# A change to a kernel

A Trainium2 kernel in raw Bass. Each change is traced through the code before it is run; then its result is given, and at the end why.

## The inputs

From the reference program:

~~~python
D_MODEL = 2048
BATCH = 1
SEQ = 256
DEPTH = 1
D_RNN = 2048
N_RNN_BLOCKS = 8
RNN_BLOCK = D_RNN // N_RNN_BLOCKS
CONV_WIDTH = 4
LRU_C = 8.0
N_Q_HEADS = 32
N_KV_HEADS = 4
HEAD_DIM = 64
Q_GROUP = N_Q_HEADS // N_KV_HEADS
WINDOW = 128
ATTN_BLOCK = 128
ROPE_THETA = 10000.0
D_FF = 4 * D_MODEL
RMS_EPS = 1e-6
NEG_INF = -1e30
IN_SPLITS = (D_RNN, D_RNN, N_Q_HEADS * HEAD_DIM, N_KV_HEADS * HEAD_DIM, N_KV_HEADS * HEAD_DIM, D_MODEL, D_MODEL)
IN_OFFSETS = tuple(int(o) for o in np.cumsum(IN_SPLITS)[:-1])
D_IN = int(sum(IN_SPLITS))
ATT_HEADS = 8
ATT_QK_DIM = 64
ATT_V_DIM = 2 * ATT_QK_DIM
D_ATT = ATT_HEADS * ATT_V_DIM
D_ATT_QK = ATT_HEADS * 2 * ATT_QK_DIM
Q_BLOCK = 128
D_SSM = D_MODEL // 2
SSM_GROUP = 16
SSM_GROUPS = D_SSM // SSM_GROUP
SSM_STATE = 64
DT_MIN = 1e-3
DT_MAX = 1e-1
IN_SIZES = (D_ATT_QK, D_ATT_QK, D_ATT, D_ATT, D_SSM, D_SSM, D_MODEL, D_MODEL)
N_IN = sum(IN_SIZES)
_drawn_inputs = setup_inputs
def setup_inputs(seed=0):
    out = dict(first_inputs(seed))
    for name, value in second_inputs(seed + 1).items():
        if name != "x":
            out[name + "_2"] = value
    return out
def setup_inputs(seed=0):
    import zlib
    import numpy as np
    out = dict(_drawn_inputs(seed))
    spreads = {}
    factors = {'b_rg_a': 8.0,
     'b_rg_x': 8.0,
     'attn_sinks': 3.726,
     'ln_gain_2': 8.0,
     'q_norm_gain_2': 8.0,
     'k_norm_gain_2': 8.0,
     'lambda_q1_2': 8.0,
     'lambda_k1_2': 8.0,
     'lambda_q2_2': 64.0,
     'lambda_k2_2': 64.0,
     'subln_gain_2': 64.0,
     'ssm_lambda_re_2': 64.0,
     'ssm_lambda_im_2': 64.0,
     'ssm_log_dt_2': 64.0,
     'ssm_b_re_2': 64.0,
     'ssm_b_im_2': 64.0,
     'ssm_c_re_2': 64.0,
     'ssm_c_im_2': 64.0,
     'ssm_d_2': 7.525,
     'w_glu_2': 3.001,
     'b_glu_2': 64.0}
    for name, (base, spread) in spreads.items():
        noise = np.random.default_rng([zlib.crc32(name.encode()), seed]).standard_normal(out[name].shape)
        drawn = base * np.exp(spread * noise) if base else spread * noise
        out[name] = __import__('jax').numpy.asarray(drawn.astype(out[name].dtype))
    for name, factor in factors.items():
        out[name] = (out[name] * factor).astype(out[name].dtype)
    return out
~~~

## The kernel

This version passes the check below. Parts that the changes do not touch are left out, as marked.

~~~python
from contextlib import ExitStack, contextmanager
import numpy as np
import concourse.bass as bass
from concourse import mybir
P = 128
F32 = mybir.dt.float32
F32R = mybir.dt.float32r
I32 = mybir.dt.int32
ALU = mybir.AluOpType
ACT = mybir.ActivationFunctionType
AX = mybir.AxisListType
ds = bass.ds
SEQ, D, DFF = 256, 2048, 8192
TT = SEQ // P
KT = D // P
NC = 512
QPC = NC // P
RING = 4
LEAD = RING - 1
NH = D // NC
# ... lines 21 to 30 left out
class Chain:
    def __init__(self, eng, sem):
        self.eng, self.sem, self.base, self.n, self.at, self.per = eng, sem, 0, 0, None, 0
# ... lines 34 to 37 left out
    def wait(self):
        value = self.base + self.n
        self.eng.wait_ge(self.sem, value if self.at is None else self.at * self.per + value)
# ... lines 41 to 44 left out
    def loop(self, i, times, per):
        assert self.at is None
        self.base += self.n
        self.at, self.per, self.n = i, per, 0
        yield
        assert self.n == per, f"the body adds {self.n}"
        self.base += per * times
        self.at, self.n = None, 0
# ... lines 53 to 56 left out
    at, out = 0, {}
# ... lines 58 to 64 left out
def griffin_block_then_ssm_block(nc, a, inv_freq, out):
    with ExitStack() as ctx:
# ... lines 67 to 74 left out
        def sem(name):
            return ctx.enter_context(nc.semaphore(name))
# ... lines 77 to 79 left out
        h_hi = sb("h_hi", [P, KT, SEQ], F32R)
        h_lo = sb("h_lo", [P, KT, SEQ], F32R)
        slab_dg, slab_dgr = two_views("slab_dg", [P, 2 * KT, SEQ])
        slab_d, slab_g = slab_dg[:, 0:KT, :], slab_dg[:, KT:2 * KT, :]
# ... lines 84 to 89 left out
        tmp = sb("tmp", [P, TT, NC])
# ... lines 91 to 122 left out
        acc = [ps(f"acc{n}", [P, 2 * NC]) for n in range(2)]
        tps = ps("tps", [P, 2 * NC])
        sides = ps("sides", [P, 2 * NC])
        side = [sides[:, n * NC:(n + 1) * NC] for n in range(2)]
        raw_landed = [sem(f"raw_landed{s}") for s in range(RING)]
        acc_free = [sem(f"acc_free{n}") for n in range(2)]
        hi_ready, lo_ready, pe_used = sem("hi_ready"), sem("lo_ready"), sem("pe_used")
        stg_ready, tps_ready, tps_hi = sem("stg_ready"), sem("tps_ready"), sem("tps_hi")
# ... lines 131 to 136 stand in the diff
        out_landed = sem("out_landed")
        x_landed = [sem(f"x_landed{c}") for c in range(NH)]
        gain_landed = sem("gain_landed")
        rows_landed = [sem(f"rows_landed{n}") for n in range(2)]
        ident_ready, pt_ready, cols_ready = sem("ident_ready"), sem("pt_ready"), sem("cols_ready")
# ... lines 142 to 146 left out
        x_new, row_ready, row_copied = sem("x_new"), sem("row_ready"), sem("row_copied")
# ... lines 148 to 152 left out
        conv_ready, rg_done, w_ready = sem("conv_ready"), sem("rg_done"), sem("w_ready")
        xc_read, tap_ready = sem("xc_read"), sem("tap_ready")
# ... lines 155 to 191 left out
        S = KT // 2
        K8 = 8
        PAIR = S + K8 // 2
        U_KV, U_QX = 0, 1
# ... lines 196 to 211 left out
        T_K, T_QX = NH, NH + 1
# ... lines 213 to 254 left out
        def lin(i, stride, const):
            return const if i is None else i * stride + const
# ... lines 257 to 271 left out
        xr_c = i4
        yr_c = [k_t[:, :, :], xc4]
        turned4 = xc4
        rec4 = tmp[:, :, :].rearrange("p t (k c) -> p (t k) c", c=SEQ)
        a4 = tmp2[:, :, :].rearrange("p t (k c) -> p (t k) c", c=SEQ)
        rstd, half_rstd = small[:, 6:8], small[:, 10:12]
        row = t_low
        block = ctx.enter_context(nc.Block())
        def load_rows(eng, rows, tile, landed):
            at = sum(n for _, n in FIRST_ROWS[:1]) if rows is OTHER_ROWS else 0
            for name, n in rows:
                src = a[name]
                if name == "conv_w":
                    src = src[0].rearrange("w (r c) -> (w r) c", c=P)
                elif len(src.shape) == 3:
                    src = src[0].rearrange("(r g) s -> r (g s)", g=2)
                else:
                    src = src[0].rearrange("(r c) -> r c", c=P)
                eng.dma_start(stg[at:at + n, tile, 0:P], src).then_inc(landed, 16)
                at += n
        @block.sync
        def _(sp):
            x_in = a["x"][0].rearrange("(t p) d -> p t d", p=P)
            x_view = slab_i[:, :, :].rearrange("p (t k) c -> p t (k c)", t=TT)
            def load(weights, col, k0, g, s):
                if not isinstance(g, int) or g >= RING:
                    sp.wait_ge(lo_ready, g - LEAD)
                src = weights[k0 * P:(k0 + 2) * P, col]
                sp.dma_start(raw[:, s % RING, :, :], src.rearrange("(t p) n -> p t n", p=P)).then_inc(raw_landed[s % RING], 16)
            def unit(weights, col, g0, k_tiles=KT, k0=0):
                for s in range(k_tiles // 2):
                    load(weights, col, k0 + 2 * s, g0 + s, s)
# ... lines 304 to 361 left out
        def _(pool):
# ... lines 363 to 377 left out
            pool.dma_start(freq[:], inv_freq.rearrange("(o f) -> o f", o=1).broadcast_to([P, 32])).then_inc(side_landed, 16)
            pool.dma_start(sinks[:], a["attn_sinks"].broadcast_to([P, 32])).then_inc(side_landed, 16)
            pool.dma_start(small[:, 0:2].bitcast(I32), a["positions"][0].rearrange("(t p) -> p t", p=P),
                           allow_slow_non_contiguous=True).then_inc(side_landed, 16)
            pool.dma_start(keep[:, 0, :].bitcast(I32), a["positions"].broadcast_to([P, SEQ])).then_inc(side_landed, 16)
# ... lines 383 to 386 left out
            pool.dma_start(sub_gain[:], a["subln_gain_2"].broadcast_to([P, P])).then_inc(lam_landed, 16)
            pool.dma_start(s5p[:, 10:12, :].rearrange("p a t -> p (a t)"),
                           a["ssm_log_dt_2"].broadcast_to([P, 64])).then_inc(lam_landed, 16)
            for n, name in enumerate(("lambda_q1_2", "lambda_k1_2", "lambda_q2_2", "lambda_k2_2")):
                pool.dma_start(lam_rows[:, n, :], a[name].broadcast_to([P, 64])).then_inc(lam_landed, 16)
            def phase(f, j):
                pool.wait_ge(k_ready, lin(f, 8, j + 1))
                chain.mark(pool.tensor_tensor(turn_f, t_row, phi[:, 0, 0:1].broadcast_to([P, SEQ]), ALU.mult))
                chain.link(pool.tensor_tensor(t_low[:, :], t_row, phi[:, 1, 0:1].broadcast_to([P, SEQ]), ALU.mult))
# ... lines 396 to 403 left out
            for n in range(0, 5, 2):
                pool.wait_ge(ms_ready, n // 2 + 1)
                pool.tensor_tensor(small[:, 6:8], small[:, 4:6], neg_half[:, 0:2], ALU.pow).then_inc(rstd_ready, 1)
                if n == 0:
# ... lines 408 to 413 left out
                    def normalise(i, c, p):
                        pool.wait_ge(total_ready, lin(i, 4, 4 * c + p + 1))
                        for t, at in ((0, slice(0, P)), (1, slice(P, 3 * P))):
                            r_ = att[:, 2 * p:2 * p + 2, 10 + t:11 + t].broadcast_to([P, 2, at.stop - at.start])
# ... lines 418 to 421 left out
                    def conv_sum(c, k):
                        pool.wait_ge(tap_ready, 4 * c + 4 - k)
                        o = slab_d[:, c * QPC:(c + 1) * QPC, 3 - k:]
                        ins = pool.tensor_tensor(o, o, taps[k][:, :, 3 - k:], ALU.add)
                        if k:
                            chain.link(ins)
                        else:
                            ins.then_inc(conv_ready, 1)
                    pool.sem_inc(conv_ready, 1)
                    for c in range(NH):
                        normalise(None, c, 0)
                        normalise(None, c, 1)
                        normalise(None, c, 2)
                        normalise(None, c, 3)
                        for k in (2, 1, 0):
                            conv_sum(c, k)
                        if c == 0:
                            load_rg(0)
                    pool.wait_ge(conv_ready, NH + 1)
                    load_rg(1)
                    for c in range(2, NH):
                        pool.wait_ge(rg_done, c - 1)
                        load_rg(c)
                    pool.wait_ge(pe_used, U_OUT * S)
                    pool.dma_start(slab_f[:, 0:8, :].rearrange("p k c -> p (k c)"),
                                   a["norm_mix_post"].broadcast_to([P, D])).then_inc(mix_post_landed, 16)
# ... lines 448 to 457 left out
                    pool.dma_start(slab_f[:, 8:16, :].rearrange("p k c -> p (k c)"),
                                   a["norm_mlp_post"].broadcast_to([P, D])).then_inc(post_landed, 16)
                    chain.link(pool.iota(keep[:, 1, :].bitcast(I32), [[1, SEQ]], base=0, channel_multiplier=0))
                    pool.tensor_copy(keep[:, 0, :], keep[:, 1, :].bitcast(I32)).then_inc(t_ready, 1)
                if n == 2:
                    pool.wait_ge(t_ready, 1)
                    with pool.Fori(0, NH - 1) as f:
                        with chain.loop(f, NH - 1, 24):
# ... lines 466 to 480 left out
            def root_o(n):
                of = att2_of[n % 2]
                pool.wait_ge(o_ms, n + 1)
                chain.link(pool.tensor_tensor(of[:, 14:16], of[:, 14:16], neg_half[:, 0:2], ALU.pow))
                pool.tensor_tensor(of[:, 14:16], of[:, 14:16], of[:, 0:2], ALU.mult).then_inc(o_rstd, 1)
# ... lines 486 to 497 left out
        def tok(bank):
            return bank[:, :].rearrange("p (t n) -> p t n", t=TT)
        def feat(bank):
            return bank[:, :].rearrange("p (k c) -> p k c", c=SEQ)
        def x_bank(c, b):
            if c % 2 == 0:
                return tps[:, b * SEQ:(b + 1) * SEQ]
            return side[b // 2][:, b % 2 * SEQ:(b % 2 + 1) * SEQ]
        WARM = [22, 27]
# ... lines 507 to 513 stand in the diff
        HI_AT = LO_AT = 3
        def by_unit(places):
            tables_ = [{} for _ in range(11)]
            for at, hook in places:
                assert -S <= at < 10 * S
                tables_[at // S + 1].setdefault(at % S, []).append(hook)
            return tables_
        def placed(places, per_unit, units):
            tables = [{} for _ in range(units + 1)]
            for at, hook in places:
                n = min(at // per_unit, units)
                tables[n].setdefault(at - n * per_unit, []).append(hook)
            late = [f for at in sorted(tables[units]) for f in tables[units][at]]
            return tables[:units], late
        @block.scalar
        def _(act):
# ... lines 530 to 532 left out
            def split_hi(i, stride, const, j):
                act.wait_ge(raw_landed[j % RING], lin(i, stride // RING * 16, 16 * ((const + j) // RING + 1)))
                if i is not None or const + j >= RING:
                    act.wait_ge(pe_used, lin(i, stride, const + j - LEAD))
                nc.scalar.activation(w_hi[:, j % RING], raw[:, j % RING], ACT.Copy).then_inc(hi_ready, 1)
            def steps(i, stride, const, hooks=None, subgroups=S, start=0):
                for j in range(start, subgroups):
                    split_hi(i, stride, const, j + LEAD)
                    for f in (hooks or {}).get(j, []):
                        f()
            def unit_over(i, stride, const):
                act.wait_ge(pe_used, lin(i, stride, const + S))
            def turned_hi(dest, index, scale=1.0):
                act.wait_ge(blocks_turned, index)
                nc.scalar.activation(dest, turned4, ACT.Copy, scale=scale).then_inc(part_hi, 1)
            load_rows(act, FIRST_ROWS[:1], 0, gain_landed)
            load_rows(act, OTHER_ROWS, 0, rows_landed[0])
            def pt_copy_(n):
                act.wait_ge(pt_ready, n + 2)
                at = ((KT, P), (0, P))[n]
                nc.scalar.activation((pt1, pt2)[n][:, at[0]:at[1]], acc[1][:, (1 - n) * NC + at[0]:(1 - n) * NC + at[1]],
                                     ACT.Copy).then_inc(cols_ready, 1)
# ... lines 555 to 584 left out
            def rotary_sines():
                act.wait_ge(ang_ready, 1)
                nc.scalar.activation(sinb[:, :, :], pi2[:, 0, :], ACT.Sin)
                nc.scalar.activation(pi2[:, 1, :], pi2[:, 0, :], ACT.Sin, scale=0.5).then_inc(sin_ready, 1)
            def exponentials():
# ... lines 590 to 592 left out
                nc.scalar.activation(lru[:, 1, :], lru[:, 0, :], ACT.Exp, scale=-1.0).then_inc(e_lam_ready, 1)
            def row_copy(index):
                act.wait_ge(row_ready, index)
                nc.scalar.activation(row[:, :], side[0][:, 0:SEQ], ACT.Copy).then_inc(row_copied, 1)
            mix_gain = pt1[:, COL1["norm_mix_pre"]:COL1["norm_mix_pre"] + KT]
            act.wait_ge(pt_ready, 1)
            nc.scalar.activation(pt1[:, 0:KT], acc[1][:, 0:KT], ACT.Copy).then_inc(cols_ready, 1)
# ... lines 600 to 613 left out
            unit_over(None, 0, U_KV * S)
            act.wait_ge(rstd_ready, 1)
            for t in range(TT):
                ins = nc.scalar.activation(v_tok[:, t, :], tok(acc[0])[:, t, SEQ:2 * SEQ], ACT.Copy, scale=rstd[:, t:t + 1])
            ins.then_inc(v_ready, 1)
            def attention(i, c):
                def q_copy():
                    act.wait_ge(tps_ready, lin(i, 1, c + T_QX + 1))
                    settle()
                    nc.scalar.activation(k_c[:, :].unsqueeze(1), k_t[:, span(i, 1, c), :], ACT.Copy)
                    nc.scalar.activation(v_c, v_tok[:, :, span(i, 64, 64 * c, 64)], ACT.Copy)
                    nc.scalar.activation(q_c, feat(tps), ACT.Copy).then_inc(tps_free, 1)
                def exps(p):
                    act.wait_ge(neg_ready, lin(i, 4, 4 * c + p + 1))
                    settle()
                    for n in range(2):
                        h = 2 * p + n
                        sink = sinks[:, span(i, 8, 8 * c + h)]
                        nc.scalar.activation(att[:, h, 6:8], att[:, h, 2:4], ACT.Exp, bias=sink)
                        nc.scalar.activation(prob[p][:, n, 0:P], prob[p][:, n, 0:P], ACT.Exp, bias=att[:, h, 2:3],
                                             accum_out=att[:, h, 4:5])
                        ins = nc.scalar.activation(prob[p][:, n, P:], prob[p][:, n, P:], ACT.Exp, bias=att[:, h, 3:4],
                                                   accum_out=att[:, h, 5:6])
                    ins.then_inc(exp_ready, 1)
                def pt_copy(p):
                    act.wait_ge(pt_done, lin(i, 4, 4 * c + p + 1))
                    nc.scalar.activation(prob_t[p % 2], turned_p, ACT.Copy).then_inc(pt_copied, 1)
                def y_hi(p):
                    act.wait_ge(pv_done, lin(i, 4, 4 * c + p + 1))
# ... lines 643 to 652 stand in the diff
                            b = pt1[:, span(i, QPC, COL1["conv_b"] + QPC * c + m)]
                            ins = nc.scalar.activation(slab_d[:, span(i, QPC, QPC * c + m), :].rearrange("p o c -> p (o c)"),
                                                       xr_c[:, m, :], ACT.Identity, scale=w, bias=b)
# ... lines 656 to 676 stand in the diff
            def gates(c):
                act.wait_ge(rg_done, c + 1)
                if c:
                    act.wait_ge(y_ready, 2 * c)
                else:
                    act.wait_ge(conv_ready, NH + 1)
                for m in range(QPC):
                    nc.scalar.activation(r4[:, m, :], tps[:, m * SEQ:(m + 1) * SEQ], ACT.Tanh, scale=0.5,
                                         bias=half_b[:, c * QPC + m:c * QPC + m + 1])
                for m in range(QPC):
                    ins = nc.scalar.activation(i4[:, m, :], side[m // 2][:, m % 2 * SEQ:(m % 2 + 1) * SEQ], ACT.Tanh,
                                               scale=0.5, bias=half_b[:, KT + c * QPC + m:KT + c * QPC + m + 1])
                chain.mark(ins)
            def decays(c):
                chain.wait()
                act.wait_ge(lam_ready, 1)
                for m in range(QPC):
                    s2 = lru[:, 6, c * QPC + m:c * QPC + m + 1]
                    ins = nc.scalar.activation(rec4[:, m, :], r4[:, m, :], ACT.Exp, scale=s2, bias=s2)
                chain.link(ins)
                for m in range(QPC):
                    s2 = lru[:, 7, c * QPC + m:c * QPC + m + 1]
                    ins = nc.scalar.activation(r4[:, m, :], r4[:, m, :], ACT.Tanh, scale=s2, bias=s2)
# ... lines 700 to 712 left out
            for c in range(NH):
                u = U_YR + c
                steps(None, 0, u * S, beside_recurrence(c - 1) if c else beside_yr)
# ... lines 716 to 782 left out
            def mlp_units(f, b):
                def whole_turns(j):
# ... lines 785 to 789 left out
                    nc.scalar.activation(k_round, k_round, ACT.Copy, bias=-ROUND).then_inc(k_ready, 1)
                def halves(j):
# ... lines 792 to 796 left out
                    nc.scalar.activation(table[:, 0, :], sq5, ACT.Copy, scale=-2.0, bias=1.0).then_inc(half_ready, 1)
# ... lines 798 to 832 left out
            for t in range(TT):
                act.wait_ge(e_final, t + 1)
                nc.scalar.activation(tmp[:, t, :], e_tok[:, t, 3 * NC:], ACT.Square, accum_out=ssq[:, t, 3:4]).then_inc(sq_tile, 1)
# ... lines 836 to 852 left out
            def b_copy(c):
                act.wait_ge(b_turned, c + 1)
                nc.scalar.activation(b_t, tps[:, 0:2 * P].rearrange("p (n c) -> p n c", n=2), ACT.Copy).then_inc(b_copied, 1)
            def c_copy(c):
                act.wait_ge(c_turned, c + 1)
                nc.scalar.activation(c_t[:, 0, :], tps[:, 2 * P:3 * P], ACT.Copy)
                nc.scalar.activation(c_t[:, 1:3, :], tps[:, 2 * P:4 * P].rearrange("p (n c) -> p n c", n=2), ACT.Copy,
                                     scale=-1.0).then_inc(c_copied, 1)
            def gelu5(c):
                act.wait_ge(y5_read, c + 1)
                chain.link(nc.scalar.activation(u_feat[:, c, :], y5, ACT.Gelu_apprx_tanh))
                nc.scalar.activation(slab_fr[:, c, :], u_feat[:, c, :], ACT.Copy).then_inc(yg_ready, 1)
            def z_tanh_(c):
                act.wait_ge(acc_free[(U_ZS + c) % 2], (U_ZS + c) // 2 + 1)
                nc.scalar.activation(z_th, z_lin, ACT.Tanh, scale=0.5).then_inc(tanh_ready, 1)
# ... lines 868 to 876 left out
            for c in range(8):
# ... lines 878 to 884 left out
                for t in range(TT):
                    ins = nc.scalar.activation(dg_tok[:, t, c * NC:(c + 1) * NC], tok(acc[u % 2])[:, t, :], ACT.Copy,
                                               scale=rstd[:, t:t + 1])
# ... lines 888 to 893 left out
            for c in range(2):
# ... lines 895 to 898 left out
                for m in range(QPC):
                    ins = nc.scalar.activation(rec4[:, m, :], acc[(U_GLU + c) % 2][:, m * SEQ:(m + 1) * SEQ], ACT.Tanh,
                                               scale=0.5, bias=half_glu[:, c * QPC + m:c * QPC + m + 1])
                ins.then_inc(acc_free[(U_GLU + c) % 2], 1)
                act.wait_ge(glu_ready, c + 1)
                nc.scalar.activation(slab_fr[:, 8 + c * QPC:8 + (c + 1) * QPC, :], rec4, ACT.Copy).then_inc(glu_hi, 1)
            def qk_copy(i):
                act.wait_ge(qk_turned, i + 1)
                for n in range(2):
                    ins = nc.scalar.activation(qk_c[:, 2 * n:2 * n + 2, :], feat(tps)[:, 2 * n:2 * n + 2, :], ACT.Copy,
                                               scale=gains2[:, n:n + 1])
                ins.then_inc(qk_copied, 1)
            def exps2(n):
                of = att2_of[n % 2]
# ... lines 913 to 919 left out
            def w_copy(n):
                act.wait_ge(w2_turned, n + 1)
                nc.scalar.activation(w_t, tps[:, 0:3 * P], ACT.Copy).then_inc(w2_copied, 1)
            def o_squares(n):
                of = att2_of[n % 2]
# ... lines 925 to 934 left out
            def y2_high(i):
                act.wait_ge(y2_turned, i + 1)
                nc.scalar.activation(slab_fr[:, 2 * i:2 * i + 2, :], feat(tps)[:, 0:2, :], ACT.Copy).then_inc(y2_hi, 1)
# ... lines 938 to 945 left out
            for i in range(NH):
# ... lines 947 to 949 left out
                for t in range(TT):
                    ins = nc.scalar.activation(tmp[:, t, :], tok(acc[U_A % 2])[:, t, :], ACT.Tanh, scale=half_rstd[:, t:t + 1])
                ins.then_inc(acc_free[U_A % 2], 1)
                steps(None, 0, G_A + PAIR * i + S, beside[2 * i + 1], 4)
            def gate_unit(i, c, hooks=None):
                steps(i, PAIR, G_B + PAIR * c, hooks)
                act.wait_ge(pe_used, lin(i, PAIR, G_B + PAIR * c + S))
                if i is None and c == 0:
# ... lines 958 to 960 left out
                for t in range(TT):
                    ins = nc.scalar.activation(tmp[:, t, :], tok(acc[U_B % 2])[:, t, :], ACT.Tanh, scale=half_rstd[:, t:t + 1])
# ... lines 963 to 966 left out
            with act.Fori(0, NH - 1) as i:
# ... lines 968 to 974 left out
        def _(dve):
# ... lines 976 to 981 left out
            def steps(i, stride, const, hooks=None, subgroups=S, start=0, ahead=None):
                for j in range(start, subgroups):
                    for f in (ahead or {}).get(j, []):
                        f()
                    split_lo(i, stride, const, j + LEAD)
                    for f in (hooks or {}).get(j, []):
# ... lines 988 to 1002 stand in the diff
                for n, at in enumerate(TURN_AT):
                    hooks.setdefault(at, []).append(lambda n=n: two(n))
                return hooks
            def turned_lo(at, index, scale=1.0):
                dve.wait_ge(part_hi, index)
                V.scalar_tensor_tensor(slab_gr[:, at, :], turned4, scale, slab_dr[:, at, :].bitcast(F32),
                                       ALU.mult, ALU.subtract).then_inc(part_lo, 1)
            def mean_square(columns, sq_index):
                dve.wait_ge(sq_ready, sq_index)
                if columns > 1:
                    chain.link(V.tensor_reduce(small[:, 8:10], ssq[:, :, 0:columns], AX.X, ALU.add))
                    src = small[:, 8:10]
                else:
                    src = ssq[:, :, 0]
                V.tensor_scalar(small[:, 4:6], src, 1.0 / D, EPS, ALU.mult, ALU.add).then_inc(ms_ready, 1)
# ... lines 1018 to 1020 left out
            def root_out(index):
                dve.wait_ge(root_ms, TT * index)
                V.reciprocal(rstd, small[:, 14:16]).then_inc(rstd_ready, 1)
# ... lines 1024 to 1030 left out
            def x_low(c, hi_index, col, halves=(0, 1)):
                for half in halves:
# ... lines 1033 to 1036 left out
                    for b in (2 * half, 2 * half + 1):
                        at = c * QPC + b
                        ins = V.scalar_tensor_tensor(h_lo[:, at, :], x_bank(c, b), col[:, at:at + 1],
                                                     h_hi[:, at, :].bitcast(F32), ALU.mult, ALU.subtract)
# ... lines 1041 to 1105 left out
            def rotate(bank, heads, t, dest, twice):
                x = bank[:, t, 0:heads * 64].rearrange("p (h u f) -> p h u f", u=2, f=32)
                cos = cosb[:, t:t + 1, :].unsqueeze(1).broadcast_to([P, heads, 2, 32])
                sin = sinb[:, t:t + 1, :].unsqueeze(1).broadcast_to([P, heads, 2, 32])
                xc = tmp[:, t, 0:heads * 64].rearrange("p (h u f) -> p h u f", u=2, f=32)
# ... lines 1111 to 1113 left out
                for d in dest:
                    chain.mark(V.tensor_tensor(d[:, :, 0, :], xc[:, :, 0, :], xs[:, :, 1, :], ALU.subtract))
                    ins = V.tensor_tensor(d[:, :, 1, :], xc[:, :, 1, :], xs[:, :, 0, :], ALU.add)
                    if d is not dest[-1] or not twice:
# ... lines 1118 to 1131 left out
            dve.sem_inc(stg_ready, NH)
            dve.wait_ge(v_ready, 1)
            chain.wait()
            for t in range(TT):
                both = stg[:, t, :].rearrange("p (h e u f) -> p h e u f", e=2, u=2, f=32)
                ins = rotate(tok(acc[0]), 4, t, [both[:, :, e] for e in range(2)], t == TT - 1)
            ins.then_inc(stg_ready, 1)
            dve.wait_ge(stg_ready, T_K + 1)
# ... lines 1140 to 1146 stand in the diff
                                 t == TT - 1)
                ins.then_inc(stg_ready, 1)
                dve.wait_ge(stg_ready, lin(i, 1, c + T_QX + 1))
                dve.sem_inc(acc_free[1], 1)
            def attention(i, c):
                def soft(p):
                    dve.wait_ge(sc_ready, lin(i, 4, 4 * c + p + 1))
                    V.scalar_tensor_tensor(prob[p], score_banks, 0.125, mask[:, :].unsqueeze(1).broadcast_to([P, 2, 3 * P]),
                                           ALU.mult, ALU.add).then_inc(sc_read, 1)
                    dve.wait_ge(sc_read, lin(i, 4, 4 * c + p + 1))
                    of = att[:, 2 * p:2 * p + 2, :]
                    chain.mark(V.tensor_reduce(of[:, :, 0], prob[p][:, :, 0:P], AX.X, ALU.max))
                    chain.link(V.tensor_reduce(of[:, :, 1], prob[p][:, :, P:], AX.X, ALU.max))
                    sink = neg_sinks[:, span(i, 8, 8 * c + 2 * p, 2)].unsqueeze(2).broadcast_to([P, 2, 2])
                    V.scalar_tensor_tensor(of[:, :, 2:4], of[:, :, 0:2], -1.0, sink, ALU.mult, ALU.min).then_inc(neg_ready, 1)
                def totals(p):
                    of = att[:, 2 * p:2 * p + 2, :]
                    dve.wait_ge(exp_ready, lin(i, 4, 4 * c + p + 1))
                    chain.link(V.tensor_tensor(of[:, :, 8:10], of[:, :, 4:6], of[:, :, 6:8], ALU.add))
                    V.reciprocal(of[:, :, 10:12], of[:, :, 8:10]).then_inc(total_ready, 1)
                def y_lo(p):
                    at = span(i, QPC, QPC * c + p)
# ... lines 1169 to 1196 stand in the diff
                chain.wait()
                dve.wait_ge(w_ready, c + 1)
                V.tensor_tensor(r4, r4, reset, ALU.max).then_inc(d_ready, 1)
                V.scalar_tensor_tensor(i4, i4, 1.0, slab_d[:, c * QPC:(c + 1) * QPC, :], ALU.add, ALU.mult).then_inc(xc_read, 1)
                chain.mark(V.tensor_tensor(a4, rec4, no_reset, ALU.mult))
# ... lines 1202 to 1223 left out
                    return {3: [lambda: decay(c)], 5: [lambda: states(c)], 6: [lambda: scans(c)], 7: [lambda: y_product(c)]}
                return {3: [lambda: decay(c)], 5: [lambda: states(c)], 6: [lambda: y_product(c)], 7: [lambda: y_low(c)]}
            for c in range(NH):
                u = U_YR + c
                steps(None, 0, u * S, beside_recurrence(c - 1) if c else beside_yr)
# ... lines 1229 to 1234 stand in the diff
                u = U_MIX + 4 * c + n
                steps(i, 4 * S, u * S, hooks)
                if n % 2:
                    unit_over(i, 4 * S, u * S)
                    dve.wait_ge(acc_free[(u - 1) % 2], lin(i, 2, (u - 1) // 2 + 1))
                    V.scalar_tensor_tensor((tmp2 if n == 1 else tmp)[:, :, :], tmp[:, :, :], 1.0, tok(acc[u % 2]),
                                           ALU.add, ALU.mult).then_inc(acc_free[u % 2], 1)
                if n == 3:
                    dve.wait_ge(acc_free[u % 2], lin(i, 2, u // 2 + 1))
                    V.tensor_tensor(tmp[:, :, :], tmp[:, :, :], tmp2[:, :, :], ALU.add).then_inc(sum_ready, 1)
# ... lines 1245 to 1249 left out
            with dve.Fori(0, NH - 1) as i:
# ... lines 1251 to 1376 left out
            def mlp_units(f, b):
                for n in range(8):
# ... lines 1379 to 1393 left out
                    if n == 7 and b == NH - 1:
# ... lines 1395 to 1397 left out
                        for t, pe_over in enumerate((lambda: dve.wait_ge(acc_half, 2), lambda: unit_over(f, 8 * S, (U_END - 1) * S))):
# ... lines 1399 to 1407 left out
                    if n < 4:
                        dve.wait_ge(acc_free[u % 2], lin(f, 4, u // 2 + 1))
                        V.tensor_tensor(tmp[:, :, :], tmp[:, :, :], tmp[:, :, :], ALU.mult).then_inc(sum_ready, 1)
                    elif b == 0:
                        unit_over(f, 8 * S, u * S)
                        V.tensor_copy(e_tok[:, :, at], tok(acc[u % 2])).then_inc(acc_free[u % 2], 1)
                    else:
                        unit_over(f, 8 * S, u * S)
                        dve.wait_ge(acc_free[u % 2], lin(f, 4, u // 2 - 3))
                        V.tensor_tensor(e_tok[:, :, at], e_tok[:, :, at], tok(acc[u % 2]), ALU.add).then_inc(acc_free[u % 2], 1)
# ... lines 1418 to 1429 left out
            dve.wait_ge(row_copied, 2)
# ... lines 1431 to 1435 left out
            def z_out(c):
# ... lines 1437 to 1439 left out
                V.tensor_tensor(z_lin, feat(acc[(U_ZS + c) % 2]), rows, ALU.mult).then_inc(acc_free[(U_ZS + c) % 2], 1)
# ... lines 1441 to 1443 left out
            def rotate_in(n):
# ... lines 1445 to 1449 left out
                V.tensor_tensor(t2, bu, tables[n % 4][:, 1:2, :].broadcast_to([P, 2, SEQ]), ALU.mult).then_inc(rot_ready, 1)
# ... lines 1451 to 1510 left out
            for c in range(2):
# ... lines 1512 to 1517 left out
                to = slice(8 + c * QPC, 8 + (c + 1) * QPC)
                V.tensor_tensor(slab_hr[:, to, :], rec4, slab_fr[:, to, :].bitcast(F32), ALU.subtract).then_inc(glu_lo, 1)
            def soft2(n):
                of = att2_of[n % 2]
# ... lines 1522 to 1537 left out
                V.tensor_scalar(of[:, 4:8], of[:, 0:4], -1.0, None, ALU.mult).then_inc(neg2_ready, 1)
            def combine(n):
                of = att2_of[n % 2]
# ... lines 1541 to 1550 left out
            def o_mean_square(n):
                of = att2_of[n % 2]
                dve.wait_ge(o2_sq, n + 1)
                V.tensor_scalar(of[:, 14:16], of[:, 12:14], 1.0 / P, EPS, ALU.mult, ALU.add).then_inc(o_ms, 1)
# ... lines 1555 to 1560 left out
            def gate(n):
                h, of = n % 2, att2_of[n % 2]
# ... lines 1563 to 1591 left out
            def merge(i, c):
# ... lines 1593 to 1597 left out
                V.tensor_tensor(tmp[:, :, :], tmp[:, :, :], e_tok[:, :, span(i, NC, NC * c, NC)], ALU.add).then_inc(sum_ready, 1)
# ... lines 1599 to 1607 left out
            for c in range(NH):
# ... lines 1609 to 1611 left out
                if c == NH - 1:
                    dve.wait_ge(acc_half, 3)
                    V.tensor_tensor(x_tok[:, 0, at], x_tok[:, 0, at], tok(acc[(U_O + c) % 2])[:, 0, :], ALU.add).then_inc(x_final, 1)
                    unit_over(None, 0, G_O + c * S)
                    V.tensor_tensor(x_tok[:, 1, at], x_tok[:, 1, at], tok(acc[(U_O + c) % 2])[:, 1, :], ALU.add).then_inc(x_final, 1)
                    break
                unit_over(None, 0, G_O + c * S)
                V.tensor_tensor(x_tok[:, :, at], x_tok[:, :, at], tok(acc[(U_O + c) % 2]), ALU.add).then_inc(x_final, 1)
# ... lines 1620 to 1623 left out
        def _(pe):
            T = nc.tensor
            def products(par, k, wait, part, w, by_feature, starts=False):
# ... lines 1627 to 1635 left out
            def unit(i, g_stride, g0, u_stride, u, hi, lo, by_feature=False, hooks=None, before=None, k_tiles=KT,
# ... lines 1637 to 1641 left out
                for s in range(k_tiles // 2):
                    for f in before.get(s, []):
                        f()
                    if by_product and s < 2:
# ... lines 1646 to 1648 left out
                        for k in ks:
                            products(par, k, hi_waits[k], hi, w_hi[:, at, k % 2, :], by_feature, starts=k == 0)
                        pe.wait_ge(lo_ready, g0 + s + 1)
                        for k in ks:
                            products(par, k, hi_waits[k], hi, w_lo[:, at, k % 2, :], by_feature)
                        for k in ks:
                            ins = products(par, k, lo_waits[k], lo, w_hi[:, at, k % 2, :], by_feature)
# ... lines 1656 to 1692 left out
            def turn(i, stride, t_index, blocks=QPC):
                pe.wait_ge(stg_ready, lin(i, stride, t_index + 1))
# ... lines 1695 to 1720 left out
            def turn_rows(n):
                pe.wait_ge(rows_landed[n], 16 * len((OTHER_ROWS, SECOND_ROWS)[n]))
                T.transpose(acc[1][:, (1 - n) * NC:(1 - n) * NC + P], stg[:, n, 0:P], ident[:, :]).then_inc(pt_ready, 1)
# ... lines 1724 to 1742 left out
            def turn_gain():
                pe.wait_ge(gain_landed, 16)
                T.transpose(acc[1][:, 0:KT], stg[0:KT, 0, 0:P], ident[0:KT, 0:KT]).then_inc(pt_ready, 1)
# ... lines 1746 to 1750 left out
            unit(None, 0, U_KV * S, 0, U_KV, h_hi, h_lo, hooks={4: [lambda: turn_rows(0)], 6: [lambda: turn_rows(1)]},
                 before=before, by_product=by_product)
            pe.wait_ge(cols_ready, 3)
            def attention(i, c):
                def scores(p):
                    if p == 0:
                        pe.wait_ge(tps_free, lin(i, 1, c + T_QX + 1))
                    else:
                        pe.wait_ge(sc_read, lin(i, 4, 4 * c + p))
                    for t in range(TT):
                        for n in range(2):
                            at = slice(64 * n, 64 * n + 64)
                            ins = T.matmul(side[n][:, t * P:t * P + (t + 1) * P], q_c[at, p, t * P:(t + 1) * P],
                                           k_c[at, 0:(t + 1) * P], start=True, stop=True)
                    ins.then_inc(sc_ready, 1)
                def turn_p(p):
                    pe.wait_ge(norm_ready, lin(i, 4, 4 * c + p + 1))
                    if p:
                        pe.wait_ge(att_out, lin(i, 4, 4 * c + p))
                    for n in range(2):
                        for b in range(3):
                            at = slice(b * P, (b + 1) * P)
                            ins = T.transpose(turned_p[:, n, at], prob[p][:, n, at], ident[:, :])
                    ins.then_inc(pt_done, 1)
                def by_v(p):
                    pe.wait_ge(pt_copied, lin(i, 4, 4 * c + p + 1))
                    for t, s, b in ((0, 0, 0), (1, 0, 1), (1, 1, 2)):
                        for n in range(2):
                            ins = T.matmul(y_banks[64 * n:64 * n + 64, t, :], v_c[:, s, :], prob_t[p % 2][:, n, b * P:(b + 1) * P],
                                           start=s == 0, stop=s == t)
                    ins.then_inc(pv_done, 1)
                places = [(3, lambda: turn(i, 1, T_QX + c))]
                for p, at in enumerate(SOFT_AT):
                    places += [(SCORES_AT[p], lambda p=p: scores(p)), (TURN_P_AT[p], lambda p=p: turn_p(p)),
                               (TURN_P_AT[p] + 2, lambda p=p: by_v(p))]
                return placed(places, KT, 2)[0]
            unit(None, 0, U_QX * S, 0, U_QX, h_hi, h_lo, hooks={5: [lambda: rstd_row(1)], 9: [lambda: turn(None, 0, T_K)]})
            pe.wait_ge(tps_free, T_K + 1)
            pe.wait_ge(mask_ready, 1)
# ... lines 1790 to 1799 stand in the diff
                if c:
                    pe.wait_ge(w_ready, c)
                else:
                    pe.wait_ge(att_out, 4 * NH)
                for g in range(2):
                    for b in range(2):
                        bank = tps[:, b * NC:(b + 1) * NC] if g == 0 else side[b][:, :]
                        for m in range(2):
                            for k in range(2):
                                ins = T.matmul(bank[:, m * SEQ:(m + 1) * SEQ],
                                               rgw[c % 2][g][:, 2 * b + k, m * P:(m + 1) * P], slab_d[:, c * QPC + 2 * b + k, :],
                                               start=k == 0, stop=k == 1)
                ins.then_inc(rg_done, 1)
            for c in range(NH):
                unit(None, 0, (U_YR + c) * S, 0, U_YR + c, h_hi, h_lo, by_feature=True,
                     hooks={1: [lambda: rg(c - 1)]} if c else beside_yr)
            def mix_unit(i, c, n, hooks=None):
                hi, lo = ((h_hi, h_lo), (slab_er, slab_ir), (h_hi, h_lo), (slab_fr, slab_hr))[n]
                u = U_MIX + 4 * c + n
                unit(i, 4 * S, u * S, 4, u, hi, lo, hooks=hooks)
# ... lines 1820 to 1826 left out
            for c in range(NH):
                unit(None, 0, (U_OUT + c) * S, 0, U_OUT + c, slab_dr, slab_gr,
# ... lines 1829 to 1832 left out
            def mlp_units(f, b):
                for n in range(8):
# ... lines 1835 to 1840 left out
                    hi, lo = (h_hi, h_lo) if n < 4 else (slab_dr, slab_gr)
# ... lines 1842 to 1860 left out
            def bu_pair(n):
                if n == 0:
                    pe.wait_ge(row_copied, 2)
# ... lines 1864 to 1992 left out
~~~

## The check

Each version is built for the chip and then run in the instruction-level simulator with its race detector on. The run must end, and the outputs must be finite and agree with the reference within bounds. A version can fail by a data race, a semaphore race, a deadlock, NaN or inf, wrong values, a read of memory that it has not written, or a refusal by the build. The simulator fills memory that was never written with NaN and refuses most reads of bytes that still belong to an earlier tile.

## Change 1, to the kernel above

~~~diff
--- before.py
+++ after.py
@@ -131,6 +131,7 @@
         tps_free = sem("tps_free")
         sum_ready, blocks_turned = sem("sum_ready"), sem("blocks_turned")
         part_hi, part_lo = sem("part_hi"), sem("part_lo")
+        xr_turned = sem("xr_turned")
         side_landed = sem("side_landed")
         mix_post_landed = sem("mix_post_landed")
         post_landed, lam_landed, b_landed = sem("post_landed"), sem("lam_landed"), sem("b_landed")
@@ -507,7 +508,14 @@
         SCORES_AT = [5, 9, 15, 19]
         SOFT_AT = [k // 2 + 1 for k in SCORES_AT]
         TURN_P_AT = [13, 18, 23, 28]
-        TAPS_AT = [8, 10, 13, 13]
+        XR_TURN_AT = [1, 1, 3, 3, 5, S + 2, S + 2, S + 4]
+        TAPS_AT = [S + 5, S + 6, S + 7, S + 7]
+        LAST_TURN_AT = [1, 1, 3, 3, 4, 4, 5, 5]
+        LAST_TAPS_AT = [6, 6, 7, 7]
+        def xr_stage_of(c):
+            if c == NH - 1:
+                return tmp
+            return slab_d[:, (c + 1) * QPC:(c + 2) * QPC, :].rearrange("p k c -> p (k c)").rearrange("p (t n) -> p t n", t=TT)
         Y_ATT_AT = [(k + 3) // 2 for k in TURN_P_AT]
         ROT_AT = [9 * n // 4 - 3 for n in range(32)]
         TURN_AT = [0, 0, 0, 1, 1, 1, 2, 2]
@@ -643,10 +651,17 @@
                     settle()
                     nc.scalar.activation(slab_fr[:, span(i, QPC, QPC * c + p), :].rearrange("p o (t c) -> p (o t) c", t=TT),
                                          y_banks, ACT.Copy).then_inc(att_hi, 1)
+                def xr_stage():
+                    unit_over(None, 0, (U_QX + 1 + 2 * c) * S)
+                    if c == NH - 1:
+                        act.wait_ge(stg_ready, T_QX + c + 1)
+                    for t in range(TT):
+                        ins = nc.scalar.activation(xr_stage_of(c)[:, t, :], tok(acc[0])[:, t, :], ACT.Copy, scale=rstd[:, t:t + 1])
+                    ins.then_inc(acc_free[0], 1)
                 def conv_taps(k):
                     if k == 3:
-                        act.wait_ge(acc_free[0], lin(i, 1, c + 2))
-                        act.wait_ge(conv_ready, lin(i, 1, c + 1))
+                        act.wait_ge(xr_turned, c + 1)
+                        act.wait_ge(conv_ready, c + 1)
                     for m in range(QPC):
                         w = pt1[:, span(i, QPC, COL1["conv_w"] + KT * k + QPC * c + m)]
                         if k == 3:
@@ -656,21 +671,26 @@
                         else:
                             ins = nc.scalar.activation(taps[k][:, m, 3 - k:], xr_c[:, m, 0:SEQ - 3 + k], ACT.Copy, scale=w)
                     ins.then_inc(tap_ready, 1)
-                places = [(2, q_copy)]
+                places = [(2, q_copy), (S, xr_stage)]
                 for p, at in enumerate(SOFT_AT):
                     places += [(at + 1, lambda p=p: exps(p)), (Y_ATT_AT[p] - 1, lambda p=p: pt_copy(p)), (Y_ATT_AT[p], lambda p=p: y_hi(p))]
-                places += [(at, lambda k=k: conv_taps(k)) for at, k in zip(TAPS_AT, (3, 2, 1, 0))]
-                return placed(places, S, 2)[0]
+                if c == NH - 1:
+                    places += [(S + at, lambda k=k: conv_taps(k)) for at, k in zip(LAST_TAPS_AT, (3, 2, 1, 0))]
+                    return placed(places, S, 2)[0] + [[]]
+                return placed(places, S, 2)[0] + [[(at - S, lambda k=k: conv_taps(k)) for at, k in zip(TAPS_AT, (3, 2, 1, 0))]]
             def k_copy():
                 act.wait_ge(tps_ready, T_K + 1)
                 nc.scalar.activation(k_t[:, :, :], feat(tps), ACT.Copy).then_inc(tps_free, 1)
             steps(None, 0, U_QX * S, {3: [lambda: row_copy(1)], 4: [exponentials], 5: [k_copy]})
-            with act.Fori(0, NH - 1) as i:
-                beside_xr, beside_q = attention(i, 0)
-                steps(i, 2 * S, (U_QX + 1) * S, beside_xr)
-                steps(i, 2 * S, (U_QX + 2) * S, beside_q)
-            beside_xr, beside_yr = attention(None, NH - 1)
-            steps(None, 0, (U_QX + 2 * NH - 1) * S, beside_xr)
+            late = []
+            for c in range(NH):
+                beside_xr, beside_yr, next_late = attention(None, c)
+                for at, f in late:
+                    beside_xr.setdefault(at, []).append(f)
+                late = next_late
+                steps(None, 0, (U_QX + 1 + 2 * c) * S, beside_xr)
+                if c < NH - 1:
+                    steps(None, 0, (U_QX + 2 + 2 * c) * S, beside_yr)
             def y_high(c):
                 act.wait_ge(y_ready, 2 * c + 2)
                 nc.scalar.activation(slab_er[:, c * QPC:(c + 1) * QPC, :], a4, ACT.Copy).then_inc(y_hi_ready, 1)
@@ -988,15 +1008,18 @@
                         f()
             def unit_over(i, stride, const):
                 dve.wait_ge(pe_used, lin(i, stride, const + S))
+            def turn_two(n, to, of):
+                for q in (2 * n, 2 * n + 1):
+                    a, b = divmod(q, 4)
+                    src = of[32 * a:32 * a + 32, :, :].rearrange("p t (m q i) -> p t m q i", q=4, i=32)[:, :, :, b, :]
+                    dst = to[32 * b:32 * b + 32, :, :].rearrange("p m (t q i) -> p t m q i", t=TT, q=4)[:, :, :, a, :]
+                    ins = V.transpose(dst, src)
+                return ins
             def turning(i, stride, index):
                 def two(n):
                     if n == 0:
                         dve.wait_ge(sum_ready, lin(i, stride, index + 1))
-                    for q in (2 * n, 2 * n + 1):
-                        a, b = divmod(q, 4)
-                        src = tmp[32 * a:32 * a + 32, :, :].rearrange("p t (m q i) -> p t m q i", q=4, i=32)[:, :, :, b, :]
-                        dst = turned4[32 * b:32 * b + 32, :, :].rearrange("p m (t q i) -> p t m q i", t=TT, q=4)[:, :, :, a, :]
-                        ins = V.transpose(dst, src)
+                    ins = turn_two(n, turned4, tmp)
                     if n == 7:
                         ins.then_inc(blocks_turned, 1)
                 hooks = {}
@@ -1140,7 +1163,7 @@
             dve.sem_inc(acc_free[0], 1)
             def rotate_q(i, c):
                 unit_over(i, 2 * S, (U_QX + 2 * c) * S)
-                if i is None:
+                if c == 0:
                     dve.wait_ge(tps_ready, T_K + 1)
                 for t in range(TT):
                     ins = rotate(tok(acc[1]), 8, t, [stg[:, t, :].rearrange("p (h u f) -> p h u f", u=2, f=32)],
@@ -1169,28 +1192,33 @@
                     hi, lo = (s[:, at, :].rearrange("p o (t c) -> p (o t) c", t=TT) for s in (slab_fr, slab_hr))
                     dve.wait_ge(att_hi, lin(i, 4, 4 * c + p + 1))
                     V.tensor_tensor(lo, y_banks, hi.bitcast(F32), ALU.subtract).then_inc(att_out, 1)
+                def xr_turn(n):
+                    if n == 0:
+                        dve.wait_ge(acc_free[0], c + 2)
+                        if c:
+                            dve.wait_ge(tap_ready, 4 * c)
+                    ins = turn_two(n, xr_c, xr_stage_of(c))
+                    if n == 7:
+                        ins.then_inc(xr_turned, 1)
                 places = []
                 for p, at in enumerate(SOFT_AT):
                     places += [(at, lambda p=p: soft(p)), (at + 2, lambda p=p: totals(p)), (Y_ATT_AT[p], lambda p=p: y_lo(p))]
-                return placed(places, S, 2)[0]
-            def xr_out(i, c):
-                unit_over(i, 2 * S, (U_QX + 1 + 2 * c) * S)
-                rows_ = row[:, :].unsqueeze(1).broadcast_to([P, QPC, SEQ])
-                dve.wait_ge(row_copied, 1)
-                dve.wait_ge(conv_ready, lin(i, 1, c + 1))
-                V.tensor_tensor(xr_c, feat(acc[0]), rows_, ALU.mult).then_inc(acc_free[0], 1)
+                turns = [lambda n=n: xr_turn(n) for n in range(8)]
+                places += [(S + at, f) for at, f in zip(LAST_TURN_AT if c == NH - 1 else XR_TURN_AT, turns) if at < S]
+                late = [(at - S, f) for at, f in zip(XR_TURN_AT, turns) if at >= S and c < NH - 1]
+                return placed(places, S, 2)[0] + [late]
             steps(None, 0, U_QX * S, {3: [lambdas], 5: [softplus]})
             rotate_q(None, 0)
-            with dve.Fori(0, NH - 1) as i:
-                with chain.loop(i, NH - 1, 19):
-                    beside_xr, beside_q = attention(i, 0)
-                    steps(i, 2 * S, (U_QX + 1) * S, beside_xr)
-                    beside_q[0] = [lambda: xr_out(i, 0)] + beside_q.get(0, [])
-                    steps(i, 2 * S, (U_QX + 2) * S, beside_q)
-                    rotate_q(i, 1)
-            beside_xr, beside_yr = attention(None, NH - 1)
-            steps(None, 0, (U_QX + 2 * NH - 1) * S, beside_xr)
-            beside_yr[0] = [lambda: xr_out(None, NH - 1)] + beside_yr.get(0, [])
+            late = []
+            for c in range(NH):
+                beside_xr, beside_yr, next_late = attention(None, c)
+                for at, f in late:
+                    beside_xr.setdefault(at, []).append(f)
+                late = next_late
+                steps(None, 0, (U_QX + 1 + 2 * c) * S, beside_xr)
+                if c < NH - 1:
+                    steps(None, 0, (U_QX + 2 + 2 * c) * S, beside_yr)
+                    rotate_q(None, c + 1)
             no_reset = keep[:, 0:1, :].broadcast_to([P, QPC, SEQ])
             reset = keep[:, 1:2, :].broadcast_to([P, QPC, SEQ])
             def decay(c):
@@ -1229,6 +1257,8 @@
                 if c == 0:
                     dve.wait_ge(tps_free, T_QX + NH)
                 unit_over(None, 0, u * S)
+                if c == 0:
+                    dve.wait_ge(row_copied, 1)
                 rows_ = row[:, :].unsqueeze(1).broadcast_to([P, QPC, SEQ])
                 V.tensor_tensor(yr_c[c % 2], feat(acc[u % 2]), rows_, ALU.mult).then_inc(acc_free[u % 2], 1)
             def mix_unit(i, c, n, hooks=None):
@@ -1790,10 +1820,10 @@
             for c in range(NH - 1):
                 beside_xr, beside_q = attention(None, c)
                 u = U_QX + 1 + 2 * c
-                unit(None, 0, u * S, 0, u, h_hi, h_lo, by_feature=True, hooks=beside_xr)
+                unit(None, 0, u * S, 0, u, h_hi, h_lo, hooks=beside_xr)
                 unit(None, 0, (u + 1) * S, 0, u + 1, h_hi, h_lo, hooks=beside_q)
             beside_xr, beside_yr = attention(None, NH - 1)
-            unit(None, 0, (U_QX + 2 * NH - 1) * S, 0, U_QX + 2 * NH - 1, h_hi, h_lo, by_feature=True, hooks=beside_xr)
+            unit(None, 0, (U_QX + 2 * NH - 1) * S, 0, U_QX + 2 * NH - 1, h_hi, h_lo, hooks=beside_xr)
             def rg(c):
                 pe.wait_ge(conv_ready, c + 2)
                 pe.wait_ge(rgw_landed[c % 2], 64 * (c // 2 + 1))
~~~

### Trace

1. The diff in order.
- New semaphore `xr_turned`.
- `TAPS_AT` moves from `[8, 10, 13, 13]` to `[S+5, S+6, S+7, S+7]`. New tables are `XR_TURN_AT`, `LAST_TURN_AT` and `LAST_TAPS_AT`. `xr_stage_of(c)` is slab_d chunk c+1, or `tmp` for c = 3.
- ACT: `xr_stage` copies acc[0] with scale `rstd` and increments `acc_free[0]`. `conv_taps(3)` waits on `xr_turned`. `attention` returns a third, late list, and the `Fori` becomes a Python loop that appends late hooks to the next xr unit.
- DVE: `turn_two` is factored out. `xr_turn` fills `xr_c` (i4), `xr_out` is removed, the loop is unrolled, the `rotate_q` guard becomes `c == 0`, and the `row_copied` wait moves to the first yr output.
- PE: xr units lose `by_feature=True`.

2. Layout. Without `by_feature`, acc[0] is token-major, matching `tok(acc[0])`, and the per-partition scale `rstd[:, t:t+1]` is per token. `turn_two(n, xr_c, stage)` takes q = 2n and 2n+1, so n = 0..7 covers all 16 (a, b) block pairs. Source 32a rows, block b, go to destination 32b rows, block a. That is a complete 128x128 turn made of 32x32 blocks, which is the DVE transpose unit the Trainium skill's Vector engine page gives. Values agree with the removed product by the rstd row.

3. Stage buffers. For c = 0, 1, 2 the stage is chunk 1, 2, 3 of slab_d. Does `conv_taps(3)` of c+1 overwrite a stage still being read? It waits `xr_turned >= c+2`, after all eight turns of both c and c+1. For c = 3 `tmp` is also the rotary scratch. `act.wait_ge(stg_ready, T_QX + c + 1)` with T_QX = 5 gives 9. The increments are 4, then 5 for K, then 6 to 9 for the four `rotate_q` calls, so the last rotation is over. `decays(0)` rewrites `rec4` only after `conv_ready >= 5`, past the last taps. Closed.

4. i4 reuse. `xr_turn(0)` for c waits `tap_ready >= 4*c`, the full count of the previous chunk's taps. `acc_free[0]` starts at 1 from the DVE `sem_inc` and each `xr_stage` makes it c+2, the value `xr_turn` awaits. The ACT increment follows PE work that itself needed the earlier value. These counts fit.

5. Late hook placement on ACT. With S = 8, `TAPS_AT` is 13, 14, 15, 15, and the late list subtracts S: taps 3 at 5, taps 2 at 6, taps 1 at 7, taps 0 at 7, all in the next xr unit. `late` of c = 0 is merged into `beside_xr` of c = 1 through `beside_xr.setdefault(at, []).append(f)`, so after whatever is already at that step.

6. What c = 1 already holds there: `SCORES_AT` 5, 9, 15, 19 gives `SOFT_AT` 3, 5, 8, 10. `exps(0)` is at 4 and `exps(1)` at 6. `Y_ATT_AT[0] = (13+3)//2 = 8`, so `pt_copy(0)` is at 7. The ACT order in the xr unit of c = 1 is:
- step 2 `q_copy`, step 4 `exps(0)`
- step 5 `conv_taps(3)` of c = 0
- step 6 `exps(1)`, then `conv_taps(2)`
- step 7 `pt_copy(0)` of c = 1, then `conv_taps(1)`, `conv_taps(0)` of c = 0.

7. Does anything `pt_copy(0)` waits for depend on the taps queued behind it? It waits `pt_done >= 4*1+0+1 = 5`. PE raises that in `turn_p(0)` at k = 13, after `pe.wait_ge(norm_ready, 5)`. The Pool program is unchanged: for each c, `normalise` for p = 0..3, then `for k in (2, 1, 0): conv_sum(c, k)`. `normalise(None, 1, 0)` therefore stands behind `conv_sum(0, 1)`, which waits `tap_ready >= 3`, and `conv_sum(0, 0)`, which waits 4. The increment of `norm_ready` lies in lines 418 to 421, left out. The only printed Pool step between exponentials and `turn_p` is `normalise`, indexed by the same 4c+p+1.

8. Values at that moment. Taps 3 and 2 of c = 0 have raised `tap_ready` to 2. Pool finishes `conv_sum(0, 2)` and stops at 3. `norm_ready` is 4, from the four pairs of c = 0. PE stops at k = 13 wanting 5. `pt_done` stays 4, so ACT stops in `pt_copy(0)` wanting 5, and the two tap calls that would raise `tap_ready` to 3 and 4 are never reached. The cycle is ACT, PE, Pool, ACT.

9. Can another path break the cycle? `tap_ready` is incremented only in `conv_taps` in the printed code. ACT issues its own program in order; the Trainium skill's PSUM page calls the ScalarE queue strict FIFO. In the old code the taps of c sat at 8, 10, 13, 13 of the same attention, before the next xr unit, so Pool reached `normalise(c+1, 0)` freely.

10. A separate doubt: is step 7 itself reachable? `split_hi` with j = 7+3 wants `pe_used` of const+7, the end of subgroup 6. Hook k = 13 belongs to that subgroup. The printed product loops carry no hook before the last product, so the increment on that product appears to precede it; the deciding tail is left out. Either way ACT does not pass.

11. Remaining places. The last chunk places turns at yr steps 1 to 5 and taps at 6, 6, 7, 7. Pool has no later `normalise` there, so that end has no such cycle. DVE late turns at 2, 2, 4 wait for nothing new once started. `row_copied` before the first yr product still covers `row`.

12. Weighing: layout, stage reuse and counts hold. The cycle of steps 6 to 8 does not depend on timing and is met in the second xr unit, before any output. The forecast is a hang.

Verdict before the run: it deadlocks (chance of passing: 4 in 100).

### Result

The version deadlocked.

~~~text
DeadlockException: Deadlock detected!
simulate(): machine quiescent with 57 timeline(s) still parked — deadlock:
  core 0 I-10000: parked on SemWait { wait: SyncWait { sync_type: semaphore, id: 158, ant_name: Some("norm_ready"), wait_mode: sem_ge_imm, wait_value: Some(5), wait_reg: None }, receive_overhead_ns: 29 }
  core 0 I-100
~~~

## Trying a fix

Steps 6 to 8 found this fault. The shown wait, `norm_ready` at least 5, is PE's in `turn_p(0)` for c = 1; the second entry is cut after `I-100`. Taps 1 and 0 must precede `pt_copy(0)`, so `TAPS_AT` moves them to place S + 6.

~~~diff
--- before.py
+++ after.py
@@ -510,5 +510,5 @@
         TURN_P_AT = [13, 18, 23, 28]
         XR_TURN_AT = [1, 1, 3, 3, 5, S + 2, S + 2, S + 4]
-        TAPS_AT = [S + 5, S + 6, S + 7, S + 7]
+        TAPS_AT = [S + 5, S + 6, S + 6, S + 6]
         LAST_TURN_AT = [1, 1, 3, 3, 4, 4, 5, 5]
         LAST_TAPS_AT = [6, 6, 7, 7]
~~~

At step 6 `split_hi` needs only the subgroup before `turn_p(0)`, and `exps(1)` needs no Pool work. All four taps then finish before `pt_copy(0)`, so Pool reaches `normalise(None, 1, 0)`. The counts stay the same, and the same order serves c = 1 and 2. The remaining risk is a second fault behind the hang: `i4`, `tmp` and the slab_d stages live at new times, and some of their other users are in left-out lines. Chance of passing: 74 in 100.

The patched version passed the check.

The pass confirms the cycle and its cure; no chip ran the patched version. The patch cures the fault, adds no wait, and gives up only the place S + 7 for taps 1 and 0. "Taps 1 and 0 must precede `pt_copy(0)`" is too strong: Pool's `conv_sum(c, k)` calls, moved behind `normalise(None, c + 1, 0)`, would open the cycle too. For the users of `i4`, `tmp` and the slab_d stages in left-out lines, the pass in the simulator is the only evidence.

## Why change 1 failed

The deciding rule is that a wait blocks everything later in its engine's program. In the code that wait is ACT's for `pt_done` in `pt_copy(0)`, with taps 1 and 0 behind it. Before the change the taps of c came before the xr unit of c + 1. The same unsatisfiable waits would hang a chip (not run); the skill's page on debugging hangs lists them as a cause.

The trace in hindsight. The forecast was right, and by the real cause; steps 6 to 8 decided it. The increment of `norm_ready` stands in left-out lines, as step 7 says, and the wait value in the message supports that reading. Step 10 rested on a left-out tail, and its doubt changes nothing: if ACT stopped in `split_hi` instead, the taps would still be unreached. The patched version keeps the layout, staging and turns, so its pass supports steps 2 to 4 in the simulator.

To carry over. When a change delays one engine's producers into a later unit, list the steps now ahead of them on that engine, and check that no other engine must consume the delayed results before it can serve those steps.
